# A change to a kernel

A Trainium2 kernel in raw Bass. Each change is traced through the code before it is run; then its result is given, and at the end why.

## The inputs

From the reference program:

~~~python
D_MODEL = 1024
BATCH = 1
SEQ = 1024
DEPTH = 1
N_META = 16
SSD_HEAD_DIM = 64
SSD_INNER = D_MODEL
SSD_HEADS = SSD_INNER // SSD_HEAD_DIM
SSD_GROUPS = 2
SSD_STATE = 128
SSD_CONV = 4
CHUNK = 128
SB_HEAD_DIM = 64
SB_WIDTH = D_MODEL
SB_HEADS = SB_WIDTH // SB_HEAD_DIM
Q_BLOCK = 128
MIX_WIDTH = SSD_INNER + SB_WIDTH
D_FF = 256 * ((8 * D_MODEL // 3 + 255) // 256)
FFN_CONV = 3
EPS = 1e-6
XBC_WIDTH = SSD_INNER + 2 * SSD_GROUPS * SSD_STATE
OFF_Z = 0
OFF_XBC = OFF_Z + SSD_INNER
OFF_DT = OFF_XBC + XBC_WIDTH
OFF_Q = OFF_DT + SSD_HEADS
OFF_K = OFF_Q + SB_WIDTH
OFF_V = OFF_K + SB_WIDTH
IN_COLS = OFF_V + SB_WIDTH
D_MIX = D_MODEL
NORM_EPS = 1e-6
GLA_HEADS = 4
GLA_DK = 64
GLA_DV = 128
GLA_KW = GLA_HEADS * GLA_DK
GLA_VW = GLA_HEADS * GLA_DV
GLA_GATE_RANK = 16
GLA_TAU = 16.0
GLA_CHUNK = 64
RWKV_HEAD = 64
RWKV_W = D_MIX - GLA_VW
RWKV_HEADS = RWKV_W // RWKV_HEAD
RWKV_DECAY_RANK = 64
RWKV_A_RANK = 64
RWKV_GN_EPS = 64e-5
GLA_IN = sum(GLA_SPLITS)
def setup_inputs(seed=0):
    out = dict(first_inputs(seed))
    for name, value in second_inputs(seed + 1).items():
        if name != "x":
            out[name + "_2"] = value
    return out
def setup_inputs(seed=0):
    import zlib
    import numpy as np
    out = dict(_drawn_inputs(seed))
    spreads = {}
    factors = {'ssd_conv_b': 5.757,
     'ffn_conv_b': 8.0,
     'gla_gate_bias_2': 5.15,
     'gla_norm_w_2': 4.399,
     'rwkv_w_up_2': 5.16,
     'rwkv_a0_2': 6.796,
     'rwkv_k_k_2': 15.944,
     'rwkv_k_a_2': 3.761,
     'rwkv_ln_w_2': 4.801,
     'rwkv_ln_b_2': 22.3}
    for name, (base, spread) in spreads.items():
        noise = np.random.default_rng([zlib.crc32(name.encode()), seed]).standard_normal(out[name].shape)
        drawn = base * np.exp(spread * noise) if base else spread * noise
        out[name] = __import__('jax').numpy.asarray(drawn.astype(out[name].dtype))
    for name, factor in factors.items():
        out[name] = (out[name] * factor).astype(out[name].dtype)
    return out
~~~

## The kernel

This version passes the check below. Parts that the changes do not touch are left out, as marked.

~~~python
from contextlib import ExitStack
import math
import concourse.bass as bass
from concourse import mybir
F32 = mybir.dt.float32
F16 = mybir.dt.float16
BF16 = mybir.dt.bfloat16
U32 = mybir.dt.uint32
ALU = mybir.AluOpType
ACT = mybir.ActivationFunctionType
P = 128
D = 1024
DB = D // P
SEQ, META = 1024, 16
T = META + SEQ
BANK = 512
NT = 3
TB = 348
TW = NT * TB
NCH = 9
TP = NCH * P
HD = 64
HEADS = 16
PAIRS = HEADS // 2
XBC_B = 12
CONV = 4
# ... lines 27 to 32 left out
_COLS = {}
# ... lines 34 to 45 left out
class Phase(ExitStack):
# ... lines 47 to 51 left out
    def semaphore(self, name):
        self.used.append(self.nc.alloc_semaphore(name=name))
        return self.used[-1]
    def clear(self):
        for sem in Phase.cleared:
            self.nc.release_semaphore(sem)
        for sem in self.used:
            self.nc.gpsimd.sem_clear(sem)
        Phase.cleared[:] = self.used
class Chain:
    def __init__(self, eng, sem, base=0, alone=None):
        self.eng, self.sem, self.base, self.n, self.alone = eng, sem, base, 0, alone
    def __call__(self, ins):
# ... lines 65 to 68 left out
        else:
            self.eng.wait_ge(self.sem, self.base + self.n)
def lone_wait(S, pool, sem, value):
    pool.wait_ge(sem, value)
    pool.sem_inc(S.waited, 1)
def col(S, name, i=0, n=1):
    at, _ = _COLS[name]
    return S.cols[:, at + i:at + i + n]
def dcol(S, name, b, per=1, j=0):
    at, _ = _COLS[name]
# ... lines 79 to 81 left out
def linear_buffers(nc, ctx, w, first, kb, tag, side="left", parts=1, raw=None, like=None):
# ... lines 83 to 92 left out
    L.step = ctx.semaphore(f"w_cut_step_{tag}")
# ... lines 94 to 113 left out
def cut_first(nc, S, pool, L, slots=SLOTS):
    for s in range(L.slots_cut, slots):
        step = Chain(pool, L.step, 2 * s)
# ... lines 117 to 121 left out
def cut_weights(nc, S, pool, L, nb):
    cut_first(nc, S, pool, L)
    def one(i, s):
        step = Chain(pool, L.step, i * (2 * SLOTS) + 2 * s, alone=S)
# ... lines 126 to 135 left out
def products(nc, pe, L, xs, banks, first, nb, nt=NT, tb=TB, t0=0, after=None, ready=None):
    if first == 0:
        nc.tensor.sem_inc(L.products, SLOTS)
    def one(i, s, await_input=False):
        pe.wait_ge(L.emptied, i * SLOTS + (s + 1))
        for part in range(L.parts):
            w = s if L.parts == 1 else part
            pe.wait_ge(L.cut, (i * SLOTS + s) * L.parts + (part + 1))
# ... lines 144 to 181 left out
def norm_cut(nc, ctx, tag, src, g, kb, width, hi, lo, side="right"):
# ... lines 183 to 185 left out
    N.ysd, N.used, N.cut, N.cut_v = (ctx.semaphore(f"{n}_{tag}") for n in ("ys", "y_high", "y_cut", "y_cut_v"))
# ... lines 187 to 222 left out
def norm_phase(nc, S, tag, src, g, kb, width, out, nt=NT, tb=TB, ahead=None, sync=None, extra=None, load=None, then=None):
    kind = out[0]
    with Phase(nc) as ctx:
# ... lines 226 to 229 left out
        sem = lambda n: ctx.semaphore(f"{n}_{tag}")
        squared, odd, paired, summed, log, root, ysd, added, added_v = (sem(n) for n in (
            "squared", "odd_squared", "paired", "summed", "log", "root", "ysd", "added", "added_v"))
        landed = [sem(f"x_landed{k}") for k in range(kb)] if load else []
        padded = sem("x_padded")
        then_squared, then_summed, then_log = (sem(n) for n in ("then_squared", "then_summed", "then_log"))
# ... lines 236 to 241 left out
        ps = S.ps[:, 0:nt, 0:tb]
# ... lines 243 to 343 left out
def constants_phase(nc, S, A):
    with Phase(nc) as ctx:
        sem = lambda n: ctx.semaphore(n)
        loaded, filled = sem("params_loaded"), sem("masks_filled")
# ... lines 348 to 381 left out
def xbc_phase(nc, S, L, N, ahead):
    with Phase(nc) as ctx:
        raw = ctx.enter_context(nc.sbuf_tensor("xbc_raw", [P, SLOTS, CONV - 1 + TW], F32))
        acc = ctx.enter_context(nc.sbuf_tensor("xbc_acc", [P, SLOTS, TW], F32))
        sem = lambda n: ctx.semaphore(n)
        N.y = [raw[:, s, CONV - 1:] for s in range(SLOTS)] + [acc[:, s, :] for s in range(SLOTS)]
        zeroed, copied, conv, conv_step, silu = (sem(n) for n in ("conv_zeroed", "raw_copied", "conv_done", "conv_step", "silu_done"))
        with nc.Block() as block:
# ... lines 390 to 403 left out
            def _(act):
                nc.scalar.sem_inc(L.emptied, SLOTS)
# ... lines 406 to 408 left out
                with act.Fori(0, XBC_B // SLOTS) as i:
                    for s in range(SLOTS):
                        act.wait_ge(L.products, done(L, i * SLOTS + s))
                        act.wait_ge(conv, i * SLOTS + (s + 1))
                        nc.scalar.activation(fm(raw[:, s, CONV - 1:]), psum_tn(S, s)[:, :, 0:TB], ACT.Copy,
                                             scale=1.0 / WSCALE).then_inc(copied, 1)
                        act.wait_ge(copied, i * SLOTS + (s + 1))
                        nc.scalar.sem_inc(L.emptied, 1)
# ... lines 417 to 420 left out
            def _(dve):
                cut_by_vector(nc, S, dve, N)
                nc.vector.memset(raw[:, :, 0:CONV - 1], 0.0).then_inc(zeroed, 1)
                nc.vector.sem_inc(conv, SLOTS)
                nc.vector.sem_inc(silu, SLOTS)
                with dve.Fori(0, XBC_B // SLOTS) as i:
                    for s in range(SLOTS):
                        b = i * SLOTS + s
                        step = Chain(dve, conv_step, b * (CONV - 1))
                        dve.wait_ge(copied, i * SLOTS + (s + 1))
# ... lines 431 to 444 left out
Z_AHEAD = 2 * NT
Z_STEP = [3, 3] + [2] * 6 + [0]
Z_GATE = {0: 3, 3: 5, 5: 6, 7: DB}
def z_plan():
    at, fill, done_ = Z_AHEAD, [], []
# ... lines 450 to 454 left out
Z_FILL, Z_DONE = z_plan()
# ... lines 456 to 459 left out
def ssd_phase(nc, S, L, Lq):
    QUADS, QH = 4, 4
    with Phase(nc) as ctx:
        sb = lambda n, shape: ctx.enter_context(nc.sbuf_tensor(n, shape, F32))
        sem = lambda n: ctx.semaphore(n)
# ... lines 465 to 477 left out
        (s_low, s_act, s_dt, s_scan, s_cum, s_dat, s_tok, s_zero, s_lin, s_out, s_silu, s_cb, s_xt, s_off, s_diag, s_st,
         s_ea, s_tot, s_seg, s_exp, s_dec, s_gap, s_bt, s_cbm, s_m, s_xdt, s_t, s_y, s_decd, s_state, s_xdec) = (sem("ssd_" + n) for n in (
            "low", "act", "dt", "scan", "cum", "dat", "tok", "zero", "lin", "out", "silu", "cb", "xt", "off", "diag", "st",
            "ea", "tot", "seg", "exp", "dec", "gap", "bt", "cbm", "m", "xdt", "t", "y", "decd", "state", "xdec"))
        s_row = [[sem(f"ssd_row{i}{g}") for g in range(2)] for i in range(2)]
        ps = S.ps
# ... lines 484 to 487 left out
        at = lambda c: slice(c * P, (c + 1) * P)
        with nc.Block() as block:
            @block.sync
            def _(sp):
                def rows(c, g):
                    if c >= 2:
                        sp.wait_ge(s_diag, 2 * (c - 2) + g + 1)
                    sp.dma_start(seg2[:, c % 2, 8 * g:8 * g + 8, :], cum_d[8 * g:8 * g + 8, at(c)].partition_broadcast(P)).then_inc(s_row[c % 2][g], 16)
# ... lines 496 to 500 left out
                sp.wait_ge(s_scan, NCH)
# ... lines 502 to 517 left out
            def _(pool):
                def cut(b):
# ... lines 520 to 522 left out
                    nc.gpsimd.tensor_scalar(raw, raw, WSCALE, 1.0, ALU.mult, ALU.mult).then_inc(L.step, 1)
                    pool.wait_ge(L.step, 2 * b + 1)
                    pool.wait_ge(s_lin, NT * (b - SLOTS + 1))
                    nc.gpsimd.tensor_scalar(hi, raw, 1.0, 1.0, ALU.mult, ALU.mult).then_inc(L.step, 1)
                    pool.wait_ge(L.step, 2 * b + 2)
# ... lines 528 to 546 left out
                for s in range(SLOTS):
                    pool.wait_ge(s_lin, NT * (DB - SLOTS + s + 1))
                    cut_first(nc, S, pool, Lq, s + 1)
            @block.tensor
            def _(pe):
                def linear(g):
                    b, n = g // NT, g % NT
                    pe.wait_ge(L.cut, b + 1)
                    if g >= 2:
                        pe.wait_ge(s_out, g - 1)
# ... lines 557 to 562 left out
                    last.then_inc(s_lin, 1)
# ... lines 564 to 610 left out
                pe.wait_ge(s_scan, NCH)
# ... lines 612 to 641 left out
            def _(act):
                def place(g):
                    b, n = g // NT, g % NT
                    act.wait_ge(s_lin, g + 1)
                    nc.scalar.activation(S.z[:, b, n * TB:(n + 1) * TB], lin_ps(g), ACT.Copy, scale=1.0 / WSCALE).then_inc(s_out, 1)
                def gates(b0, b1):
                    if b0 == b1:
                        return
                    act.wait_ge(s_out, NT * b1)
# ... lines 651 to 666 left out
                def begin(c):
# ... lines 668 to 672 left out
                    rows = seg2[:, s, :, :].rearrange("p (b a) n -> p b a n", a=2)
                    for a in range(2):
                        nc.scalar.activation(ea2[a * HD:(a + 1) * HD, s, :, :], rows[a * HD:(a + 1) * HD, :, a, :], ACT.Exp).then_inc(s_ea, 1)
# ... lines 676 to 705 left out
                for c in range(NCH):
                    fill, more = Z_FILL[c], c + 1 < NCH
                    if more:
# ... lines 709 to 712 left out
                    if more:
# ... lines 714 to 718 left out
                    if more:
# ... lines 720 to 725 left out
                    if more:
# ... lines 727 to 734 left out
            def _(dve):
# ... lines 736 to 765 left out
                def output(c, g):
# ... lines 767 to 769 left out
                    nc.vector.tensor_tensor(S.xbc[:, mine, at(c)], yt[:, mine, :], diag_ps.rearrange("p (a n) -> p a n", a=4), ALU.add).then_inc(s_y, 1)
# ... lines 771 to 794 left out
                for c in range(NCH):
                    x = S.dt[:, 1, at(c)]
                    nc.vector.tensor_tensor_scan(x, x, x, 0.0, ALU.add, ALU.min).then_inc(s_scan, 1)
# ... lines 798 to 810 left out
                for c in range(NCH):
                    more = c + 1 < NCH
# ... lines 813 to 816 left out
                    if more:
# ... lines 818 to 822 left out
                    if more:
# ... lines 824 to 836 left out
QKV_B = 3 * PAIRS
NSTEP = 9
STEPS = PAIRS * NSTEP
LAG = 2
GROUPS = 3 * NT
class Step:
    def __init__(self, n):
        self.n, self.p, self.j = n, n // NSTEP, n % NSTEP
        self.rows = P if self.j else META
        self.keys = META + P * self.j
        self.wide = min(self.keys, SEQ)
        self.q0 = META + P * (self.j - 1) if self.j else 0
        self.k0 = SEQ - P * self.j
        self.slot = self.j % 3
    def cuts(self):
        return [(at, min(at + BANK, self.wide)) for at in range(0, self.wide, BANK)]
# ... lines 853 to 855 left out
ATT = [Step(n) for n in range(STEPS)]
def turns():
    out, count = {}, {"all": 0, "full": 0, "meta": 0, "pv": 0}
    for s in range(STEPS + LAG):
        mine = []
        if s < STEPS and ATT[s].j == 1:
            mine += [("v", ATT[s].p, i) for i in range(3)]
        if s >= LAG:
            mine += [("w", s - LAG, i) for i in range(1 + len(ATT[s - LAG].full()))]
        out[s] = []
        for kind, of, i in mine:
            r = Names()
            r.kind, r.of, r.i, r.at = kind, of, i, count["all"]
            count["all"] += 1
            if kind == "w":
                form = "full" if i else "meta"
                r.slot, r.form = count[form], form
                count[form] += 1
                r.pv = count["pv"]
                count["pv"] += 1
            out[s].append(r)
    return out
TURNS = turns()
LAST_TURN = {n: TURNS[n + LAG][-1].at for n in range(STEPS)}
# ... lines 880 to 885 stand in the diff
        sem = lambda n: ctx.semaphore(f"att_{n}")
        sb = lambda n, shape, dt=F32: ctx.enter_context(nc.sbuf_tensor(f"att_{n}", shape, dt))
        q, k, v = sb("q", [P, 2, T]), sb("k", [P, 2, T]), sb("v", [P, T + META])
        vt, vm = sb("v_tokens", [P, 2, NSTEP - 1, P]), sb("v_meta", [2 * META, 2, P])
        beta = [sb(f"beta{i}", [P, 2, min(META + P * (6 + i), SEQ)]) for i in range(3)]
        keep = sb("keep", [P, 2, SEQ])
        mq = sb("meta_weights", [P, 3, 2, META])
        beta_more, keep_more = sb("beta_more", [P, 2, META]), sb("keep_more", [P, 2, META])
# ... lines 894 to 901 stand in the diff
        ytile = lambda n: slice(n * TB, (n + 1) * TB)
        flat = S.ps[:, :, :].rearrange("p a n -> p (a n)")
# ... lines 904 to 910 stand in the diff
            @block.sync
            def _(sp):
                for b in range(SLOTS, QKV_B):
                    sp.wait_ge(L.cut, b - SLOTS + 1)
                    sp.dma_start(L.raw[:, b % SLOTS, :], L.w[L.first + b]).then_inc(L.landed[b % SLOTS], 16)
                for s in range(SLOTS):
                    sp.wait_ge(L.cut, QKV_B - SLOTS + s + 1)
                    sp.dma_start(Lo.raw[:, s, :], Lo.w[2 * s]).then_inc(Lo.landed[s], 16)
            @block.gpsimd
            def _(pool):
                def cut(b, part):
                    w = b % SLOTS
                    raw, hi, lo = L.raw[:, w, :], L.hi[:, w, :], L.lo[:, w, :]
                    if part == 0:
                        pool.wait_ge(L.landed[w], 16 * (b // SLOTS + 1))
                        nc.gpsimd.tensor_scalar(raw, raw, WSCALE, 1.0, ALU.mult, ALU.mult).then_inc(L.step, 1)
                    elif part == 1:
                        pool.wait_ge(L.step, 2 * b + 1)
                        pool.wait_ge(s_lin, NT * (b - SLOTS + 1))
                        nc.gpsimd.tensor_scalar(hi, raw, 1.0, 1.0, ALU.mult, ALU.mult).then_inc(L.step, 1)
                    else:
                        pool.wait_ge(L.step, 2 * b + 2)
# ... lines 933 to 946 stand in the diff
                for part in range(3):
                    cut(3, part)
                cut(4, 0)
                for n in range(STEPS + 1):
                    if n >= 1:
                        for a in range(2):
                            weights(n - 1, a)
                    if n < STEPS:
                        b, part = 3 * ATT[n].p + 4 + (ATT[n].j + 1) // 3, (ATT[n].j + 1) % 3
                        if b < QKV_B:
                            cut(b, part)
                    if n < STEPS and ATT[n].p == PAIRS - 1 and ATT[n].j in (1, 2):
                        s = ATT[n].j - 1
                        pool.wait_ge(s_lin, NT * (QKV_B - SLOTS + s + 1))
                        cut_first(nc, S, pool, Lo, s + 1)
            @block.tensor
            def _(pe):
                def linear(g, k0, k1):
                    b, n = g // NT, g % NT
                    if k0 == 0:
                        pe.wait_ge(L.cut, b + 1)
                        if g >= 2:
                            pe.wait_ge(s_out, g - 1)
# ... lines 970 to 975 left out
                    if k0 < k1 == DB:
                        last.then_inc(s_lin, 1)
                def scores(n):
                    t = ATT[n]
                    if t.j == 0:
                        pe.wait_ge(s_out, GROUPS * t.p + 2 * NT)
                    pe.wait_ge(s_keep, 2 * n)
                    qs = [q[half(a), t.p % 2, t.q0:t.q0 + t.rows] for a in range(2)]
                    ks = [k[half(a), t.p % 2, t.k0:T] for a in range(2)]
                    for lo_, hi_ in t.cuts():
                        for a in range(2):
                            last = nc.tensor.matmul(z_ps(a)[0:t.rows, lo_:hi_], qs[a], ks[a][:, lo_:hi_], start=True, stop=(lo_ > 0))
                    for a in range(2):
                        last = nc.tensor.matmul(z_ps(a)[0:t.rows, 0:t.rows], S.one16[0:t.rows, 0:t.rows], S.never16[0:t.rows, P - t.rows:P],
                                                start=False, stop=True)
                    if t.j == 3:
                        for a in range(2):
# ... lines 993 to 999 stand in the diff
                            pe.wait_ge(s_out, GROUPS * (r.of + 1))
                        for m in range(4 * r.i, min(4 * r.i + 4, NSTEP)):
                            if m == NSTEP - 1:
                                last = nc.tensor.transpose(turn_ps[0:2 * META, 0:P], v[:, m * P:T + META], S.ident[:, :])
                            else:
                                last = nc.tensor.transpose(turn_ps[:, (m % 4) * P:(m % 4 + 1) * P], v[:, m * P:(m + 1) * P], S.ident[:, :])
                    else:
# ... lines 1007 to 1016 stand in the diff
                def values(r):
                    t = ATT[r.of]
                    pe.wait_ge(s_copied, r.at + 1)
                    if r.i == 0:
                        if r.of:
                            pe.wait_ge(s_o, r.of)
                        last = nc.tensor.matmul(o_ps(r.of), vm[:, t.p % 2, :], wm[:, r.slot % 2, 0:t.rows],
                                                start=True, stop=(t.j == 0), skip_group_check=True)
                    else:
                        for i, (a, m) in enumerate(t.full()[r.i - 1]):
                            last = nc.tensor.matmul(o_ps(r.of)[half(a)], vt[:, t.p % 2, NSTEP - 1 - t.j + m, half(a)], wt[:, r.slot % WT, i, :],
                                                    start=False, stop=(m == t.j - 1), skip_group_check=True)
                    last.then_inc(s_pv, 1)
                for g in range(GROUPS):
                    linear(g, 0, DB)
                    if g == NT - 1:
                        pe.wait_ge(s_yacc, DB - 1)
# ... lines 1034 to 1042 stand in the diff
                        if g < QKV_B * NT:
                            linear(g, DB * i // len(rounds), DB * (i + 1) // len(rounds))
                        if i and rounds[i - 1].kind == "w":
                            values(rounds[i - 1])
                    if rounds and rounds[-1].kind == "w":
# ... lines 1048 to 1053 stand in the diff
                    b, n = g // NT, g % NT
                    p, kind = b // 3, b % 3
                    w = min(TB, T - n * TB)
                    act.wait_ge(s_lin, g + 1)
                    if kind == 0:
                        if p >= 2:
                            act.wait_ge(s_z, NSTEP * (p - 1))
                        out = q[:, p % 2, n * TB:n * TB + w]
                    else:
                        if kind == 2 and p >= 1:
                            act.wait_ge(s_turn, V_TURN[p - 1] + 1)
                        x = k[:, p % 2, :] if kind == 1 else v[:, :]
                        first, end = T - 1 - n * TB, T - 1 - n * TB - w
                        out = x[:, first:end:-1] if end >= 0 else x[:, first::-1]
                        if kind == 2 and n == 0:
                            nc.scalar.activation(v[:, T + META - 1:T - 1:-1], lin_ps(g)[:, 0:META], ACT.Copy, scale=1.0 / WSCALE)
                    nc.scalar.activation(out, lin_ps(g)[:, 0:w], ACT.Copy, scale=1.0 / WSCALE).then_inc(s_out, 1)
                def odds(n, i):
                    t, a = ATT[n], i // 2
                    u = 2 * n + a
                    if i == 0:
                        act.wait_ge(s_z, n + 1)
                        if n >= 3:
                            act.wait_ge(s_turn, LAST_TURN[n - 3] + 1)
                    out, scale, done_ = ((beta[t.slot], 0.125, s_beta), (keep, -0.125, s_keep))[i % 2]
                    if i % 2 and u >= 2:
# ... lines 1080 to 1091 stand in the diff
                            act.wait_ge(s_pv, LAST_PV[NSTEP * (r.of - 1) - 1] + 1)
                        if r.i == 2:
                            nc.scalar.activation(vm[:, r.of % 2, half(0)], turn_ps[0:2 * META, half(0)], ACT.Copy, scale=S.of_head[0:2 * META, 0:1])
                            nc.scalar.activation(vm[:, r.of % 2, half(1)], turn_ps[0:2 * META, half(1)], ACT.Copy,
                                                 scale=S.of_head[0:2 * META, 1:2]).then_inc(s_copied, 1)
                            return
                        out, of = vt[:, r.of % 2, 4 * r.i:4 * r.i + 4, :], turn_ps.rearrange("p (a n) -> p a n", n=P)
                    elif r.form == "meta":
                        if r.slot >= 2:
                            act.wait_ge(s_pv, PV_OF["meta", r.slot - 2] + 1)
                        rows = ATT[r.of].rows
                        out, of = wm[:, r.slot % 2, 0:rows], turn_ps[0:2 * META, 0:rows]
                    else:
                        if r.slot >= WT:
                            act.wait_ge(s_pv, PV_OF["full", r.slot - WT] + 1)
                        n = len(ATT[r.of].full()[r.i - 1])
                        out, of = wt[:, r.slot % WT, 0:n, :], turn_ps[:, 0:n * P].rearrange("p (a n) -> p a n", n=P)
                    nc.scalar.activation(out, of, ACT.Copy).then_inc(s_copied, 1)
                def store(n):
                    t = ATT[n]
                    act.wait_ge(s_pv, LAST_PV[n] + 1)
                    nc.scalar.activation(S.z[:, t.p, t.q0:t.q0 + t.rows], o_ps(n), ACT.Copy).then_inc(s_o, 1)
# ... lines 1114 to 1117 left out
                    nc.scalar.activation(ysq[(i - 1) % 2] if i else yacc, S.z[:, i, 0:TW], ACT.Square).then_inc(s_ysq, 1)
                    if i in (2, 5, 7):
                        place(i // 3)
                for n in range(NT):
                    act.wait_ge(s_ysum, n + 1)
                    nc.scalar.activation(N.rs[:, ytile(n)], ysums[n], ACT.Ln, scale=1.0 / (DB * P), bias=S.eps[:, 0:1]).then_inc(s_yln, 1)
                act.wait_ge(s_yln, NT)
                nc.scalar.activation(N.rs[:, :], N.rs[:, :], ACT.Exp, scale=-0.5).then_inc(s_yroot, 1)
                nc.scalar.preload_act_table(ACT.Sigmoid)
                for j in range(DB):
                    act.wait_ge(N.ysd, j + 1)
# ... lines 1129 to 1135 stand in the diff
                            odds(s, i)
                        if i < len(rounds):
                            copy(rounds[i])
                    if s + GROUPS < QKV_B * NT:
# ... lines 1140 to 1145 stand in the diff
                    dve.wait_ge(s_ysq, k + 1)
                    if k >= 2:
                        dve.wait_ge(s_yacc, k - 1)
                    nc.vector.tensor_tensor(yacc, yacc, ysq[(k - 1) % 2], ALU.add).then_inc(s_yacc, 1)
                dve.wait_ge(s_yroot, 1)
                cut_by_vector(nc, S, dve, N)
                dve.wait_ge(N.used, N.kb)
                dve.wait_ge(N.cut_v, N.kb // 4)
                dve.wait_ge(N.cut, N.kb - N.kb // 4)
                nc.vector.memset(prod[:, :, 0:1], 1.0).then_inc(s_one, 1)
                dve.wait_ge(s_one, 1)
                def scan(n, a):
                    t, u = ATT[n], 2 * n + a
                    dve.wait_ge(s_keep, u + 1)
                    if u >= 3:
                        dve.wait_ge(s_w, u - 2)
                    out = prod[0:t.rows, u % 3, :]
                    if t.keys == t.wide:
                        x = keep[0:t.rows, a, 0:t.keys - 1]
                        nc.vector.tensor_tensor_scan(out[:, 1:t.keys], x, x, 1.0, ALU.mult, ALU.min).then_inc(s_scan, 1)
                        return
                    x, more = keep[:, a, 0:t.wide], keep_more[:, a, 0:META - 1]
                    nc.vector.tensor_tensor_scan(out[:, 1:t.wide + 1], x, x, 1.0, ALU.mult, ALU.min).then_inc(s_part, 1)
# ... lines 1169 to 1177 stand in the diff
        @block.sync
        def _(sp):
            stream_weights(sp, L, nb * L.parts)
        @block.gpsimd
        def _(pool):
            if norm:
                cut_by_pool(nc, pool, norm)
            cut_weights(nc, S, pool, L, nb * L.parts)
        @block.tensor
        def _(pe):
            products(nc, pe, L, xs, banks, 0, nb, nt, tb, t0, ready=cut_ready(norm, norm_from) if norm else None)
        if plus is None:
            @block.scalar
            def _(act):
                nc.scalar.sem_inc(L.emptied, SLOTS)
                if norm:
                    cut_by_scalar(nc, act, norm)
                for first, end, func in ((0, nb if silu is None else silu, ACT.Copy), (silu, nb, ACT.Silu)):
                    if first is None:
# ... lines 1197 to 1210 left out
        else:
            @block.vector
            def _(dve):
                nc.vector.sem_inc(L.emptied, SLOTS)
# ... lines 1215 to 1219 left out
OUT_FULL = 2
# ... lines 1221 to 1225 left out
def out_parts():
# ... lines 1227 to 1232 left out
    for i, x in enumerate(parts):
# ... lines 1234 to 1237 left out
        if not same:
            loads.append(x)
# ... lines 1240 to 1249 left out
def link(ctx, tag, w, src, add, hi, lo, post_g, pre_g, buf, r=0):
# ... lines 1251 to 1253 left out
    (C.summed, C.ln, C.root, C.made, C.added, C.sq, C.acc, C.x, C.high, C.low) = (
        ctx.semaphore(f"{n}_{tag}") for n in ("summed", "ln", "root", "made", "added", "sq", "acc", "x", "high", "low"))
# ... lines 1256 to 1292 left out
def link_sum(nc, S, pe, C, i, of=None):
    if i:
        pe.wait_ge(C.acc, (DB - 1) * (C.r + 1))
    nc.tensor.matmul(C.buf.sums(i), S.ones[:, :], C.buf.acc if of is None else of, start=True, stop=True).then_inc(C.summed, 1)
def out_phase(nc, S, A, L, Lu, N, y1, hs, acc):
    x = S.xhi, S.xlo
    with Phase(nc) as ctx:
        sem = lambda n: ctx.semaphore("o_" + n)
        sb = lambda n, shape: ctx.enter_context(nc.sbuf_tensor("out_" + n, shape, F32))
# ... lines 1302 to 1305 left out
        s_zsq, s_zacc, s_zsum, s_zln, s_zroot, s_whi, s_cut, s_pr, s_sq, s_acc, s_h = (sem(n) for n in (
            "zsq", "zacc", "zsum", "zln", "zroot", "whi", "cut", "products", "sq", "acc", "h"))
        s_landed = [sem(f"landed{i}") for i in range(RING)]
        slots = [(Lu, 0), (Lu, 1), (L, 0), (L, 1)]
        part_of = lambda kind, i: {"raw": slots[i % RING][0].raw, "hi": slots[i % RING][0].hi, "lo": slots[i % RING][0].lo}[kind][:, slots[i % RING][1], :]
# ... lines 1311 to 1323 left out
        with nc.Block() as block:
            @block.sync
            def _(sp):
                for i in range(SLOTS):
                    nc.sync.sem_inc(s_landed[i], 16)
# ... lines 1329 to 1353 left out
            def _(pe):
                def part(y):
# ... lines 1356 to 1380 left out
                for y in OUT_PARTS:
                    p, v = divmod(y.unit - OUT_FULL, OUT_PASS)
# ... lines 1383 to 1389 left out
                    part(y)
# ... lines 1391 to 1395 left out
            def _(act):
# ... lines 1397 to 1415 left out
                nc.scalar.sem_inc(s_whi, SLOTS)
# ... lines 1417 to 1465 left out
            def _(dve):
# ... lines 1467 to 1469 left out
                def more(u):
                    b, tiles = OUT_UNITS[u]
                    cols = slice(tiles[0] * TB, (tiles[-1] + 1) * TB)
                    of = sq[:, :, :].rearrange("p a n -> p (a n)") if u < OUT_FULL else sq[:, (u - OUT_FULL) % NT, :]
# ... lines 1474 to 1476 left out
                    nc.vector.tensor_tensor(acc[:, cols], acc[:, cols], of, ALU.add).then_inc(s_acc, 1)
                nc.vector.sem_inc(s_cut, SLOTS)
# ... lines 1479 to 1521 left out
FTAPS = 3
def ffn_up_phase(nc, S, L, hs, ssq):
    last = slice(2 * TB, TW)
    with Phase(nc) as ctx:
        sb = lambda n: ctx.enter_context(nc.sbuf_tensor(n, [P, TW], F32))
        sem = lambda n: ctx.semaphore("ffn_" + n)
# ... lines 1528 to 1537 left out
        s_zero, s_raw, s_step, s_conv, s_gelu, s_f, s_hi, s_lo = (sem(n) for n in ("zero", "raw", "step", "conv", "gelu", "f", "hi", "lo"))
        with nc.Block() as block:
# ... lines 1540 to 1546 left out
            def _(pe):
# ... lines 1548 to 1554 left out
                nc.tensor.sem_inc(L.products, SLOTS)
# ... lines 1556 to 1571 left out
            def _(act):
                nc.scalar.sem_inc(L.emptied, SLOTS)
# ... lines 1574 to 1582 left out
                with act.Fori(0, FFB) as i:
# ... lines 1584 to 1587 left out
                    nc.scalar.sem_inc(L.emptied, 1)
# ... lines 1589 to 1592 left out
                    nc.scalar.sem_inc(L.emptied, 1)
            @block.vector
            def _(dve):
# ... lines 1596 to 1600 left out
                with dve.Fori(0, FFB) as i:
                    step = Chain(dve, s_step, i * (FTAPS - 1))
# ... lines 1603 to 1615 left out
def ffn(nc, S, A, layer, L, hs, ssq):
    with ExitStack() as ctx:
        sb = lambda n, shape, dt: ctx.enter_context(nc.sbuf_tensor(n, shape, dt, side="right"))
        S.fhi, S.flo = sb("f_hi", [P, FFB, TW], F16), sb("f_lo", [P, FFB, TW], F16)
# ... lines 1620 to 1627 left out
SUB = 64
# ... lines 1629 to 1645 left out
def second_masks(nc, S, pool, s_set):
    step = Chain(pool, s_set)
# ... lines 1648 to 1658 left out
def second_in_phase(nc, S, A, L, N, W, D, plast):
    with Phase(nc) as ctx:
        sem = lambda n: ctx.semaphore("si_" + n)
# ... lines 1662 to 1686 left out
        (s_up, s_lin, s_out, s_w64, s_hi, s_x, s_sum, s_ab, s_bon, s_g, s_tanh, s_sg, s_a, s_sq, s_ex, s_ln, s_rs, s_exps, s_step, s_mixed, s_kk,
         s_cum, s_em, s_max, s_am, s_rkr, s_rv, s_kn, s_bn, s_fin, s_pool, s_asb, s_at, s_solve, s_inv, s_cols, s_y, s_gv, s_ga) = (sem(n) for n in (
            "up", "lin", "out", "w64", "hi", "x", "sum", "ab", "bon", "g", "tanh", "sg", "a", "sq", "ex", "ln", "rs", "exps", "step", "mixed", "kk",
            "cum", "em", "max", "am", "rkr", "rv", "kn", "bn", "fin", "pool", "asb", "at", "solve", "inv", "cols", "y", "gv", "ga"))
        s_parked = [sem(f"parked{b}") for b in range(RWKV_P)]
        s_tp, s_tok, s_gs, s_gam, s_ds, s_st, s_o, s_oc, s_gsq, s_ss, s_ssc = (sem("g" + n) for n in (
# ... lines 1693 to 1697 left out
        turn_ps = S.ps[:, 4:6, :].rearrange("p a n -> p (a n)")[:, 0:6 * P]
# ... lines 1699 to 1715 left out
        with nc.Block() as block:
            @block.sync
            def _(sp):
                sp.dma_start(up[:, :], A["decay_a_up"]).then_inc(s_up, 16)
                sp.dma_start(gate_up[:, :], A["gate_up"]).then_inc(s_up, 16)
                def park(b):
                    for kind, src, ready in ((KAP_KIND, kap, None), (BT_KIND, bt, (s_fin, b + 1)), (RT_KIND, ub(b, R_), (s_rv, 2 * b + 2)),
# ... lines 1723 to 1727 left out
                        sp.dma_start(D.units[:, :, kind, b, :].rearrange("c p t -> p c t"), src.rearrange("p (c t) -> p c t", t=P)).then_inc(s_parked[b], 16)
# ... lines 1729 to 1754 left out
            def _(pool):
# ... lines 1756 to 1765 left out
                def keys(b):
# ... lines 1767 to 1785 left out
            def _(pe):
                ready = cut_ready(N)
                def linear(i, between):
                    pe.wait_ge(L.cut, i + 1)
                    if i >= SLOTS:
                        pe.wait_ge(s_out, i - SLOTS + 1)
# ... lines 1792 to 1809 left out
                    last.then_inc(s_lin, 1)
# ... lines 1811 to 1826 left out
                def removal(b):
# ... lines 1828 to 1833 left out
                    for c in range(NUNIT):
                        for par in range(2):
                            for hh in range(2):
                                rows, cols = slice(hh * HD, (hh + 1) * HD), slice((2 * c + par) * SUB, (2 * c + par + 1) * SUB)
# ... lines 1838 to 1840 left out
                def unit_turns(c):
                    pe.wait_ge(s_gv, 9)
                    pe.wait_ge(s_out, GLA0 + GV + GLA_HEADS)
# ... lines 1844 to 1860 left out
                def unit_outputs(c):
# ... lines 1862 to 1865 left out
                    for n in range(2):
                        pe.wait_ge(s_st, 2 * c + n)
                        for h in range(GLA_HEADS):
                            at = (h // 2) * P + n * SUB
                            last = nc.tensor.matmul(o_ps[h % 2][:, at:at + SUB], gst[head(h), (2 * c + n) % 3, h // 2, :], q[head(h), h // 2, unit(c, n)],
                                                    start=False, stop=(n == 1 and h >= 2))
                    last.then_inc(s_o, 1)
# ... lines 1873 to 1882 left out
                for i in range(SECOND_B + 2):
# ... lines 1884 to 1887 left out
                    b, kind = divmod(i - R0, 3)
# ... lines 1889 to 1905 left out
                    if i == GLA0 + 2:
                        pe.wait_ge(s_out, GLA0 + GLR + 1)
# ... lines 1908 to 1921 left out
            def _(act):
                def high(i):
                    if i < SECOND_B:
                        act.wait_ge(s_w64, i)
                        if i >= SLOTS:
                            act.wait_ge(s_lin, i - SLOTS + 1)
                        nc.scalar.activation(L.hi[:, i % SLOTS, :], L.raw[:, i % SLOTS, :], ACT.Copy).then_inc(s_hi, 1)
                def empty(i):
                    act.wait_ge(s_lin, i + 1)
# ... lines 1931 to 1946 left out
                    nc.scalar.activation(fm(place(i), 2), banks(i), func, scale=1.0 / WSCALE).then_inc(s_out, 1)
# ... lines 1948 to 1974 left out
                def unit_out(c):
                    act.wait_ge(s_o, c + 1)
# ... lines 1977 to 2016 left out
            def _(dve):
                cut_by_vector(nc, S, dve, N)
                step = Chain(dve, s_step)
# ... lines 2020 to 2082 left out
                def substitute(n0, n1):
# ... lines 2084 to 2088 left out
                    for n in range(n0, n1):
                        w = HALF - 1 - n
                        part = tmp[:, 0:2 * n * w].rearrange("p (s j i) -> p s j i", s=2, j=n)
# ... lines 2092 to 2140 left out
                def unit_state(c):
                    dve.wait_ge(s_ds, c + 1)
                    for n in range(2):
                        at = 2 * c + n
# ... lines 2145 to 2160 left out
def rwkv_units_phase(nc, S, D, W, plast, L, merged, parked_h, back):
    H = RWKV_H
    with Phase(nc) as ctx:
        sb = lambda n, shape: ctx.enter_context(nc.sbuf_tensor("ru_" + n, shape, F32))
        sem = lambda n: ctx.semaphore("ru_" + n)
        part = lambda ap, at, n: ap[:, at:at + n]
# ... lines 2167 to 2186 left out
        s_mean, s_dev, s_sq, s_var, s_ln, s_rs, s_v, s_hi, s_lo, s_gl, s_grs, s_gv, s_ghi, s_glo, s_back, s_lin, s_res = (sem("f" + n) for n in (
            "mean", "dev", "sq", "var", "ln", "rs", "v", "hi", "lo", "gl", "grs", "gv", "ghi", "glo", "back", "lin", "res"))
        s_bonus = [sem(f"bonus{s}") for s in range(2)]
        FSTEPS = 3
# ... lines 2191 to 2211 left out
        with nc.Block() as block:
# ... lines 2213 to 2255 left out
            def _(pe):
# ... lines 2257 to 2278 left out
                def turned(c, b, kind):
# ... lines 2280 to 2336 left out
                def values(c):
                    s = c % 2
                    pe.wait_ge(s_gc, c + 1)
                    for k, h in kh:
                        nc.tensor.matmul(h_ps[k][half(h), state_cols(h)], tkv[sub(k), s, 0, h % RWKV_P, h // RWKV_P, :],
                                         tkv[sub(k), s, 1, h % RWKV_P, h // RWKV_P, :], start=first(h), stop=False)
                    for k, h in kh:
                        last = nc.tensor.matmul(h_ps[k][half(h), state_cols(h)], tokb[sub(k), h % RWKV_P, h // RWKV_P, :], nw[sub(k), h, 1, :],
                                                start=False, stop=False)
                    last.then_inc(s_h, 1)
                    for h in ORDER:
                        last = nc.tensor.matmul(y_ps[half(h), y_cols(h)], nw[:, h, 1, :], rb[:, s, h, :], start=False, stop=False)
                    last.then_inc(s_hy, 1)
                def recur(c, k):
# ... lines 2351 to 2359 left out
                    for h in ORDER:
                        at = (h % RWKV_P) * P + k * SUB
# ... lines 2362 to 2431 left out
            def _(dve):
# ... lines 2433 to 2452 left out
                def keys(c):
# ... lines 2454 to 2465 left out
                def result(c):
                    step = Chain(dve, s_v, FSTEPS * c)
                    yc, bc, at = y[:, c % 2, :, :], bonus[:, c % 2, :, :], slice(c * P, (c + 1) * P)
# ... lines 2469 to 2579 left out
    return nc.dram_tensor(name, shape, dt, kind="Internal").ap()
def second_layer(nc, S, A, out):
# ... lines 2582 to 2588 left out
    with Phase(nc) as ctx:
        sb = lambda e, n, shape, dt=F32, **kw: e.enter_context(nc.sbuf_tensor(n, shape, dt, **kw))
        S.same, S.incl2 = (sb(ctx, n, [P, P]) for n in ("same_chunk", "incl2"))
        S.incl, S.excl, S.eye2 = (sb(ctx, n, [P, SUB]) for n in ("incl", "excl", "eye2"))
        S.scan = sb(ctx, "scan_starts", [P, SEQ])
        plast = sb(ctx, "rwkv_last", [P, RWKV_P, NSUB])
        s_set, s_parked, s_result = (ctx.semaphore(n) for n in ("masks_set", "h_parked", "result_out"))
        S.xhi, S.xlo = (sb(ctx, n, [P, DB, SEQ], F16, side="right") for n in ("second_x_hi", "second_x_lo"))
# ... lines 2597 to 2614 left out
def persistent(nc, ctx, S):
    sb = lambda n, shape, dt=F32: ctx.enter_context(nc.sbuf_tensor(n, shape, dt))
    S.cols = sb("params", [P, NCOL])
    S.ones = sb("ones", [P, P])
    S.ident = sb("ident", [P, P])
    S.upper = sb("upper", [P, P])
    S.strict = sb("strict", [P, P])
    S.one16, S.never16 = sb("one16", [P, P], BF16), sb("never16", [P, P], BF16)
    S.eps = sb("eps", [P, 1])
    S.gn_eps = sb("gn_eps", [P, 1])
    S.of_head = sb("of_head", [P, 2])
    S.waited = ctx.enter_context(nc.semaphore("waited"))
    S.ps = ctx.enter_context(nc.psum_tensor("ps", [P, 8, BANK], F32))
def program(nc, A, out):
    with ExitStack() as ctx:
        S = Names()
# ... lines 2631 to 2633 left out
        S.z = ctx.enter_context(nc.sbuf_tensor("z", [P, DB, TP], F32))
        x_scope = ExitStack()
        S.free_x = x_scope.close
        S.xhi, S.xlo = (x_scope.enter_context(nc.sbuf_tensor(n, [P, DB, TW], F16)) for n in ("x_hi", "x_lo"))
# ... lines 2638 to 2664 left out
        S.h = S.z[:, :, 0:TW]
        S.h_flat = S.z[:, :, :].rearrange("p a n -> p (a n)")
# ... lines 2667 to 2669 left out
def lay_out(inputs):
# ... lines 2671 to 2673 left out
    def put(name, a, per=1):
        at, n = _COLS[name]
# ... lines 2676 to 2684 left out
        elif name in ("ssd_dt_bias", "ssd_a_log"):
# ... lines 2686 to 2728 left out
~~~

## The check

Each version is built for the chip and then run in the instruction-level simulator with its race detector on. The run must end, and the outputs must be finite and agree with the reference within bounds. A version can fail by a data race, a semaphore race, a deadlock, NaN or inf, wrong values, a read of memory that it has not written, or a refusal by the build. The simulator fills memory that was never written with NaN and refuses most reads of bytes that still belong to an earlier tile.

## Change 1, to the kernel above

~~~diff
--- before.py
+++ after.py
@@ -880,6 +880,10 @@
 PV_OF = {(r.form, r.slot): r.pv for s in TURNS for r in TURNS[s] if r.kind == "w"}
 LAST_PV = {n: TURNS[n + LAG][-1].pv for n in range(STEPS)}
 V_TURN = {p: max(r.at for r in TURNS[p * NSTEP + 1] if r.kind == "v") for p in range(PAIRS)}
+ALONE = STEPS - NSTEP
+ALONE_TURNS = [r for s in range(ALONE, STEPS + LAG) for r in TURNS[s]]
+FIRST_ALONE = ALONE_TURNS[0].at
+TURN_BANKS = (0, 1, 6)
 def attention_phase(nc, S, L, Lo, N):
     WT = 3
     with Phase(nc) as ctx:
@@ -894,8 +898,8 @@
         prod = sb("kept", [P, 3, TW])
         wt, wm = sb("w_turned", [P, WT, 4, P]), sb("w_meta", [2 * META, 2, P])
         N.y = [prod[:, j, :] for j in range(2)]
-        (s_lin, s_out, s_z, s_beta, s_keep, s_one, s_scan, s_w, s_turn, s_copied, s_pv, s_o, s_more, s_part) = (sem(n) for n in (
-            "lin", "out", "z", "beta", "keep", "one", "scan", "w", "turn", "copied", "pv", "o", "more", "part"))
+        (s_lin, s_out, s_z, s_beta, s_keep, s_one, s_scan, s_w, s_turn, s_copied, s_pv, s_o, s_more, s_part, s_meta) = (sem(n) for n in (
+            "lin", "out", "z", "beta", "keep", "one", "scan", "w", "turn", "copied", "pv", "o", "more", "part", "meta"))
         s_ysq, s_yacc, s_ysum, s_yln, s_yroot = (sem("y" + n) for n in ("sq", "acc", "sum", "ln", "root"))
         yacc, ysq = prod[:, 2, :], [prod[:, j, :] for j in range(2)]
         ysums = [S.ps[:, 2 + n, 0:TB] for n in range(NT)]
@@ -904,7 +908,7 @@
         lin_ps = lambda g: S.ps[:, g % 2, 0:TB]
         z_ps = lambda a: flat[:, (2 + 2 * a) * BANK:(4 + 2 * a) * BANK]
         z_more = flat[:, 2 * BANK:6 * BANK].rearrange("p (a n) -> p a n", a=2)[:, :, BANK:BANK + META]
-        turn_ps = S.ps[:, 6, :]
+        turn_bank = lambda r: S.ps[:, 6 if r.at < FIRST_ALONE else TURN_BANKS[(r.at - FIRST_ALONE) % 3], :]
         half = lambda a: slice(a * HD, (a + 1) * HD)
         o_ps = lambda n: S.ps[:, 7, 0:ATT[n].rows]
         with nc.Block() as block:
@@ -933,14 +937,14 @@
                         nc.gpsimd.tensor_tensor(lo, raw, hi, ALU.subtract).then_inc(L.cut, 1)
                 def weights(n, a):
                     t, u = ATT[n], 2 * n + a
-                    x = beta[t.slot][0:t.rows, a, 0:t.wide]
+                    main = t.keys - META
+                    if not main:
+                        nc.gpsimd.sem_inc(s_w, 1)
+                        return
+                    x = beta[t.slot][0:t.rows, a, 0:main]
                     pool.wait_ge(s_scan, u + 1)
                     pool.wait_ge(s_beta, u + 1)
-                    main = t.keys - META
-                    m = x[:, main:t.keys] if t.keys == t.wide else beta_more[:, a, :]
-                    if main:
-                        nc.gpsimd.tensor_tensor(x[:, 0:main], x[:, 0:main], prod[0:t.rows, u % 3, 0:main], ALU.mult)
-                    nc.gpsimd.tensor_tensor(mq[0:t.rows, t.slot, a, :], m, prod[0:t.rows, u % 3, main:t.keys], ALU.mult).then_inc(s_w, 1)
+                    nc.gpsimd.tensor_tensor(x, x, prod[0:t.rows, u % 3, 0:main], ALU.mult).then_inc(s_w, 1)
                 for part in range(3):
                     cut(2, part)
                 cut_by_pool(nc, pool, N)
@@ -993,7 +997,11 @@
                             last = nc.tensor.matmul(z_more[:, a, :], q[half(a), t.p % 2, T - P:T], k[half(a), t.p % 2, SEQ:T], start=True, stop=True)
                     last.then_inc(s_z, 1)
                 def turn(r):
-                    if r.at:
+                    turn_ps = turn_bank(r)
+                    if r.at >= FIRST_ALONE:
+                        pe.wait_ge(s_out, GROUPS * PAIRS)
+                        pe.wait_ge(s_copied, r.at - 2)
+                    elif r.at:
                         pe.wait_ge(s_copied, r.at)
                     if r.kind == "v":
                         if r.i == 0:
@@ -1007,10 +1015,11 @@
                         t = ATT[r.of]
                         w = beta[t.slot]
                         if r.i == 0:
-                            pe.wait_ge(s_w, 2 * r.of + 2)
+                            pe.wait_ge(s_meta, 2 * r.of + 2)
                             last = nc.tensor.transpose(turn_ps[0:2 * META, 0:t.rows], mq[0:t.rows, t.slot, :, :].rearrange("p a n -> p (a n)"),
                                                        S.ident[0:t.rows, 0:t.rows])
                         else:
+                            pe.wait_ge(s_w, 2 * r.of + 2)
                             for i, (a, m) in enumerate(t.full()[r.i - 1]):
                                 last = nc.tensor.transpose(turn_ps[:, i * P:(i + 1) * P], w[:, a, m * P:(m + 1) * P], S.ident[:, :])
                     last.then_inc(s_turn, 1)
@@ -1034,9 +1043,8 @@
                         for n in range(NT):
                             nc.tensor.matmul(ysums[n], S.ones[:, :], yacc[:, ytile(n)], start=True, stop=True).then_inc(s_ysum, 1)
                 pe.wait_ge(s_yln, NT)
-                for s in range(STEPS + LAG):
-                    if s < STEPS:
-                        scores(s)
+                for s in range(ALONE):
+                    scores(s)
                     rounds, g = TURNS[s], s + GROUPS
                     for i, r in enumerate(rounds):
                         turn(r)
@@ -1048,6 +1056,20 @@
                         values(rounds[-1])
                     if not rounds and g < QKV_B * NT:
                         linear(g, 0, DB)
+                turned = []
+                def values_behind(n):
+                    while len(turned) > n:
+                        r = turned.pop(0)
+                        if r.kind == "w":
+                            values(r)
+                for s in range(ALONE, STEPS + LAG):
+                    if s < STEPS:
+                        scores(s)
+                    for r in TURNS[s]:
+                        turn(r)
+                        turned.append(r)
+                        values_behind(2)
+                values_behind(0)
             @block.scalar
             def _(act):
                 def place(g):
@@ -1080,12 +1102,13 @@
                         act.wait_ge(s_scan, u - 1)
                     if i == 3 and t.j == 3:
                         if t.p:
-                            act.wait_ge(s_w, 2 * (n - 3))
+                            act.wait_ge(s_meta, 2 * (n - 3))
                             act.wait_ge(s_turn, LAST_TURN[n - 4] + 1)
                         nc.scalar.activation(beta_more[:, :, :], z_more, ACT.Sigmoid, scale=0.125)
                         nc.scalar.activation(keep_more[:, :, :], z_more, ACT.Sigmoid, scale=-0.125).then_inc(s_more, 1)
                     nc.scalar.activation(out[0:t.rows, a, 0:t.wide], z_ps(a)[0:t.rows, 0:t.wide], ACT.Sigmoid, scale=scale).then_inc(done_, 1)
                 def copy(r):
+                    turn_ps = turn_bank(r)
                     act.wait_ge(s_turn, r.at + 1)
                     if r.kind == "v":
                         if r.of >= 2:
@@ -1129,7 +1152,7 @@
                     nc.scalar.activation(N.hi[:, j, 0:N.width], N.y[j % len(N.y)], ACT.Copy).then_inc(N.used, 1)
                     if NT + j < GROUPS:
                         place(NT + j)
-                for s in range(STEPS + LAG):
+                for s in range(ALONE):
                     rounds = TURNS[s]
                     for i in range(max(4, len(rounds))):
                         if s < STEPS and i < 4:
@@ -1140,6 +1163,18 @@
                         place(s + GROUPS)
                     if s >= LAG:
                         store(s - LAG)
+                for s in range(ALONE, STEPS + LAG):
+                    rounds = TURNS[s]
+                    for i in range(4):
+                        if s < STEPS:
+                            odds(s, i)
+                        if i < 2 and i < len(rounds):
+                            copy(rounds[i])
+                        if i == 1 and s > ALONE:
+                            store(s - LAG - 1)
+                    for r in rounds[2:]:
+                        copy(r)
+                store(STEPS - 1)
             @block.vector
             def _(dve):
                 for k in range(1, DB):
@@ -1169,9 +1204,17 @@
                     dve.wait_ge(s_more, t.p + 1)
                     dve.wait_ge(s_part, 2 * t.p + a + 1)
                     nc.vector.tensor_tensor_scan(out[:, t.wide + 1:t.keys], more, more, out[:, t.wide:t.wide + 1], ALU.mult, ALU.min).then_inc(s_scan, 1)
+                def meta_weights(n, a):
+                    t, u = ATT[n], 2 * n + a
+                    dve.wait_ge(s_scan, u + 1)
+                    dve.wait_ge(s_beta, u + 1)
+                    main = t.keys - META
+                    m = beta[t.slot][0:t.rows, a, main:t.keys] if t.keys == t.wide else beta_more[:, a, :]
+                    nc.vector.tensor_tensor(mq[0:t.rows, t.slot, a, :], m, prod[0:t.rows, u % 3, main:t.keys], ALU.mult).then_inc(s_meta, 1)
                 for s in range(STEPS):
                     for a in range(2):
                         scan(s, a)
+                        meta_weights(s, a)
 def linear_phase(nc, S, L, xs, nb, out, nt=NT, tb=TB, t0=0, plus=None, after=None, silu=None, norm=None, norm_from=0):
     banks = lambda s: S.ps[:, nt * s:nt * s + nt, :]
     with nc.Block() as block:
~~~

### Trace

1. The hunks in order.
- Constants: `ALONE = 72 - 9 = 63`, `ALONE_TURNS`, `FIRST_ALONE` (below, F), `TURN_BANKS = (0, 1, 6)`.
- New semaphore `s_meta`.
- `turn_ps` becomes `turn_bank(r)`: bank 6 before F, then 0, 1, 6 in rotation.
- Pool `weights`: only the main columns. At j = 0 it is a bare `nc.gpsimd.sem_inc(s_w, 1)`.
- PE `turn`: new waits on `s_out` and `s_copied`. The i = 0 round waits on `s_meta`, the others on `s_w`.
- PE loop: the old form for s < 63. For s = 63..73 there is a queue `turned` with `values_behind(2)`.
- ACT: the j = 3 guard uses `s_meta`, and `copy` takes the rotating bank. For s >= 63 a new loop puts `store(s - LAG - 1)` after i = 1.
- DVE: `meta_weights` follows each `scan` and writes `mq`.

2. `meta_weights` operands. At j = 0, main = 0 and the operands are `beta[0:16, a, 0:16]` and `prod[0:16, u%3, 0:16]`. At j = 7, keys = wide = 912 and main = 896, inside `beta1` (912 wide). At j = 8, keys = 1040 and wide = 1024, so `beta_more` is read; prod columns 1024..1039 fit in TW = 1044. All are SBUF fp32, legal on DVE. RAW on prod closes with `dve.wait_ge(s_scan, u + 1)`, RAW on beta with `dve.wait_ge(s_beta, u + 1)`.

3. Is an `mq` slot still being read by PE when DVE rewrites it? The slot is j % 3, reused after 3 steps. `odds(n, 0)` waits `s_turn >= LAST_TURN[n-3] + 1` before beta(n), and DVE waits for that beta. Closed. `beta_more` at n = 9p+3 waits `s_meta >= 18p`, which covers the last reader, u = 18p-1. Pool touches columns 0:main and DVE touches main:keys, so they are disjoint.

4. Is prod slot u%3 free for scan u? Pool's read of u-3 closes with `s_w >= u - 2`. DVE's own read by meta u-3 is an earlier instruction on the same engine; the Trainium skill describes VectorE's queue as strict FIFO, and `meta_weights(u-1)` has waited for scan u-1, issued after that read.

5. The bare `sem_inc` on `s_w`. Iteration n = 9 issues `weights(8, 0)` and `weights(8, 1)` with completion increments (17th and 18th), then `cut(7, 1)`. Iteration 10 issues two bare increments. No line waits for the multiplies of step 8 between them: `cut(7, 1)` waits `L.step` and `s_lin`. The Trainium skill's PSUM page warns that a sequencer-only increment can fire while earlier engine work is in flight. Scan u = 20 waits `s_w >= 18`, and PE's full rounds of step 8 also wait for 18. A bare increment could supply that value early. This is a possible semaphore race; whether it is reported depends on how `sem_inc` is modelled on this queue, which no printed line shows.

6. Turn banks. Linear groups are g = s + 9 < 72, so the last is issued at s = 62 and banks 0 and 1 have no linear work from 63 on. `pe.wait_ge(s_out, 72)` covers ACT's reads of them. Turn r reuses the bank of r-3 and waits `s_copied >= r.at - 2`, exactly three turns back. Turn F+2 takes bank 6, last used by F-1, and waits for F copies. Scores hold banks 2..5 and outputs bank 7. Closed.

7. Rounds per step. `full()` is left out, but its users index m up to `t.j - 1` over two heads, and `wt` holds 4 blocks a round. Step 61 (j = 7, 14 blocks) and step 62 (j = 8, 16 blocks) each have at least four full rounds plus meta. Step 63 (j = 0) has no full block, as `stop=(t.j == 0)` on the meta matmul agrees: one round.

8. PE at s = 63: `scores(63)`, then turns A0..A4 of step 61. `values_behind(2)` leaves [A3, A4]. At s = 64 the turns are v0, v1, v2, B0..B4 (step 62). A3 is served after v0 and A4 after v1. B0's values wait `s_o >= 62`, which is store(61). The end state is [B3, B4].

9. ACT at s = 64: odds 0, copy v0, odds 1, copy v1, `store(61)`. That store waits for A4's values, which PE issues after turn v1 without needing anything later from ACT than A4's copy and earlier stores. It passes. Then come odds 2 and 3, and copies v2, B0..B4.

10. PE at s = 65: `scores(65)` waits `s_keep >= 130`, supplied by step 64. The only turn is C0 (step 63). The queue becomes [B3, B4, C0], so one item, B3, is popped. [B4, C0] remains, and values(B4) has not been issued. PE moves to s = 66, where `scores(66)` first executes `pe.wait_ge(s_keep, 2 * n)` with 132.

11. ACT at s = 65: `odds(65, 0)`, copy C0, `odds(65, 1)` (s_keep = 131). Then `if i == 1 and s > ALONE: store(s - LAG - 1)` is store(62), which executes `act.wait_ge(s_pv, LAST_PV[62] + 1)`. `LAST_PV[62] = TURNS[64][-1].pv`, which is B4. That increment comes only from values(B4), which PE issues after `scores(66)` and turn D0.

12. Can anything else supply either side? `s_keep` reaches 132 only through `odds(65, 3)`, which ACT issues after store(62). `s_pv` is incremented only in `values`. ACT waits for B4's values, and PE waits for the keep that ACT has not issued. Both queues run in order, so the circle closes on every schedule. DVE and Pool then starve as well.

13. Does the number of rounds in step 62 matter? B4 is simply the last of that step, and with one turn at s = 65 only B3 leaves the queue. Two turns there would have released B4; j = 0 gives one.

14. Remaining places. Stores 61..70 run in the loop and 71 after it, so all 72 are present. `r.pv` order is kept, since the queue is FIFO and v rounds are skipped. Neither removes the circle.

15. Ranking. The wait circle at s = 65 between `store(62)` and `scores(66)` is certain. The unordered `sem_inc` on `s_w` would be met earlier in time but is only possible. The forecast is a deadlock in the last pair of heads, with a semaphore race as the alternative.

Verdict before the run: it deadlocks (chance of passing: 3 in 100).

### Result

The version failed with a semaphore race.

~~~text
SemaphoreRace: DVE (I-10400) waits for semaphore $203 att_w >= 17, which can be met by Pool (I-3459) (incremented it to 17) and also by Pool (I-3466) (incremented it to 19), Pool (I-3467) (incremented it to 20): on hardware the wait may pass after either.
~~~

## Trying a fix

Step 5 found it: DVE's `att_w >= 17` is scan u = 19; Pool's 19 and 20 are step 9's bare increments, unordered behind 17. Each needs all earlier increments landed, so `s_w >= u` precedes it. Steps 10 to 12's circle is mended too, by releasing B4 at s = 65.

~~~diff
--- before.py
+++ after.py
@@ -940,4 +940,5 @@
                     main = t.keys - META
                     if not main:
+                        pool.wait_ge(s_w, u)
                         nc.gpsimd.sem_inc(s_w, 1)
                         return
@@ -1069,5 +1070,5 @@
                         turn(r)
                         turned.append(r)
-                        values_behind(2)
+                        values_behind(min(2, len(TURNS[s])))
                 values_behind(0)
             @block.scalar
~~~

Increments 19 and 20 now follow 17 and 18, and Pool waits only for its own earlier work, so no circle is added. At s = 65 the single turn leaves one item queued: B3 and B4 are valued before `scores(66)`, which frees `store(62)`. At s = 66 the second turn releases C0 for `store(63)`; later steps have two or more turns. The remaining risk is a fault in left-out lines or in the new bank rotation. Chance of passing: 87 in 100.

The patched version passed the check.

The run confirms that the two edits together remove the reported race and that the program ends; neither was tested alone, and the patched version was not run on a chip. It cures the fault: at every j = 0 step after the first, not only at step 9, Pool now waits for the multiplies of the step before. "Each needs all earlier increments landed" is stricter than the rule, since order after the waits would serve too; for u = 19 the first wait and queue order already suffice. The check reported no further fault.

## Why change 1 failed

An increment that a wait did not count but that could stand in for one it counted is safe only when ordered after that wait or after the increments it counted. The Trainium skill's PSUM page gives the reason: semaphore operations run on the sequencer, which waits only for dispatch of earlier work. Before the change every `s_w` increment, j = 0 included, rode on a `tensor_tensor`. A chip could overwrite the prod slot early.

The trace in hindsight. Step 5 found the lines and the missing wait, then left the report open: "whether it is reported depends on how `sem_inc` is modelled". Step 15 ranked it "only possible". The warning that step 5 quoted, with the rule above, was enough: a wait that an increment it did not count can also meet is a fault whatever the timing. It arises at step 9, while the circle needs step 65, so it is met first. Step 5 named u = 20 and value 18; u = 19 and 17 come earlier.

The wait circle of steps 10 to 12 follows from the printed lines, with the turn counts inferred because `full()` is left out, but was never reached in a run. The second edit rests on the same counts. The patched version cannot show it, because `values_behind(min(2, len(TURNS[s])))` leaves one item at s = 65.

Step 4 is false in its first half: "Pool's read of u-3 closes with `s_w >= u - 2`" fails first at u = 19 and 20, where a bare increment could meet the wait. Its second half, on DVE's own read of prod, rests on queue order and the wait on scan u-1; the patched version left that as it was, and the check reported no race there.

To carry over. When a compute instruction's completion increment is replaced by a bare `sem_inc` on one path, check that it is ordered after the earlier compute increments of the same semaphore, or after each wait that counts those and not it. Where neither holds, treat that wait as a semaphore race, and rank it by where it first occurs.
